# A change to a kernel

A Trainium2 kernel in raw Bass. Each change is traced through the code before it is run; then its result is given, and at the end why.

## The inputs

From the reference program:

~~~python
D_MODEL = 1024
BATCH = 1
SEQ = 1024
DEPTH = 1
GRID_W = 64
CTX_LEN = 256
D_MIX = D_MODEL
D_ATTN = D_MIX // 2
D_CONV = D_MIX - D_ATTN
HEAD_DIM = 64
N_HEADS = D_ATTN // HEAD_DIM
WIN_H = 8
WIN_W = 16
CONV_K = 3
ROPE_THETA = 10000.0
RMS_EPS = 1e-6
SPLIT_POINTS = (D_ATTN, 2 * D_ATTN, 3 * D_ATTN, 4 * D_ATTN,
                4 * D_ATTN + D_CONV, 4 * D_ATTN + 2 * D_CONV, 4 * D_ATTN + 3 * D_CONV)
D_IN = 4 * D_ATTN + 4 * D_CONV
MEM_LEN = 256
N_DIFF_HEADS = 4
DIFF_V_DIM = 2 * HEAD_DIM
N_FOX_HEADS = 8
N_MEM_HEADS = 4
MEM_HEAD_DIM = D_MODEL // N_MEM_HEADS
D_FF = 4 * D_MODEL
N_BUCKETS = 32
MAX_DISTANCE = 128
Q_BLOCK = 128
EPS = 1e-6
DIFF_QK_W = N_DIFF_HEADS * 2 * HEAD_DIM
DIFF_V_W = N_DIFF_HEADS * DIFF_V_DIM
FOX_W = N_FOX_HEADS * HEAD_DIM
IN_SPLITS = [DIFF_QK_W, DIFF_QK_W, DIFF_V_W, FOX_W, FOX_W, FOX_W, N_FOX_HEADS, D_MODEL, D_MODEL]
IN_COLS = int(sum(IN_SPLITS))
IN_OFFSETS = [int(v) for v in np.cumsum(IN_SPLITS)[:-1]]
def setup_inputs(seed=0):
    out = dict(first_inputs(seed))
    for name, value in second_inputs(seed + 1).items():
        if name != "x":
            out[name + "_2"] = value
    return out
def setup_inputs(seed=0):
    import zlib
    import numpy as np
    out = dict(_drawn_inputs(seed))
    spreads = {}
    factors = {'ctx': 3.772,
     'b_ada': 5.406,
     'q_norm_g': 8.0,
     'k_norm_g': 8.0,
     'rpb': 8.0,
     'conv_b': 8.0,
     'lambda_q1_2': 8.0,
     'lambda_k1_2': 3.299,
     'lambda_q2_2': 2.8,
     'g_subln_2': 7.045,
     'g_mix_2': 3.27,
     'g_mem_q_2': 8.0,
     'g_mem_kv_2': 8.0,
     'g_mlp_2': 8.674,
     'g_final_2': 8.732}
    for name, (base, spread) in spreads.items():
        noise = np.random.default_rng([zlib.crc32(name.encode()), seed]).standard_normal(out[name].shape)
        drawn = base * np.exp(spread * noise) if base else spread * noise
        out[name] = __import__('jax').numpy.asarray(drawn.astype(out[name].dtype))
    for name, factor in factors.items():
        out[name] = (out[name] * factor).astype(out[name].dtype)
    return out
~~~

## The kernel

This version passes the check below. Parts that the changes do not touch are left out, as marked.

~~~python
import math
from contextlib import ExitStack
import numpy as np
import concourse.bass as bass
from concourse import mybir
F = mybir.dt.float32
R = mybir.dt.float32r
ALU = mybir.AluOpType
ACT = mybir.ActivationFunctionType
AX = mybir.AxisListType
P = 128
D = 1024
T = 1024
C = 256
KT = D // P
NT = T // P
CT = C // P
BANK = 512
# ... lines 19 to 21 left out
NEG = -1.0e30
# ... lines 23 to 35 left out
FILL = {n: i for i, n in enumerate(
    ["x0", "ctx", "mix", "mem", "x1", "y", "merged", "x2", "memo", "x3"])}
NORM = {n: i for i, n in enumerate(["x0", "ctx", "mem", "x1", "x2", "x3", "final"])}
SCALED = {n: i for i, n in enumerate(["x0", "mem", "x1"])}
# ... lines 40 to 44 left out
CHUNKS = 8
V_NORM, V_MIXG, V_MEMQ, V_MEMKV, V_MLPG, V_FIN, V_BADA = 0, 8, 16, 24, 32, 40, 48
V_QG, V_KG, V_CW, V_CB, V_SUB, V_BF = 72, 73, 74, 86, 90, 91
V_SEL = V_BF + 8
V_COLS = V_SEL + 4
C_ID, C_TRI, C_ONE, C_BD = 0, 128, 256, 384
C_COLS = 512
# ... lines 52 to 55 left out
SEMS = """small_in ada_in0 ada_in1 ada_in2 ada_used ada_rows ada_turned x_in rows_in rope_in fl_in
raw_in0 raw_in1 w_hi w_split tile_done c_sig ada_step const_ready sq_ready
# ... lines 58 to 62 left out
half_done cv_step conv_done conv_out lin_evac xres_in0 xres_in1 spilled fl_proj fl_z fl_exp
fl_cum fl_out lam_step op_hi op_lo strip_in df_scores df_logits df_probs
df_inv df_comb df_pt df_pt_hi df_pt_lo df_pv df_osh df_out df_ms df_rstd df_normed df_ot df_done
# ... lines 66 to 72 stand in the diff
         "wv_done": ("fx_scores", 64), "u_copied": ("na_pt_lo", 64), "ev_read": ("fx_logits", 64),
         "a_turn": ("fx_probs", 64), "set_hi": ("fx_pt", 64), "set_lo": ("fx_pt_hi", 64),
# ... lines 75 to 81 stand in the diff
    with ctx:
        S = {n: ctx.enter_context(nc.semaphore(n)) for n in SEMS}
        S.update({n: S[old] for n, (old, _) in AGAIN.items()})
        LEFT = {n: left for n, (_, left) in AGAIN.items()}
        def alloc(stack, name, shape, dt=F):
            return stack.enter_context(nc.sbuf_tensor(name, shape, dt))
        vec = alloc(ctx, "vec", [P, V_COLS])
        con = alloc(ctx, "con", [P, C_COLS])
        mod = alloc(ctx, "mod", [P, 24, 2])
        gs = alloc(ctx, "gs", [P, KT, 2])
# ... lines 92 to 101 left out
        st = ExitStack()
# ... lines 103 to 105 left out
        act_hi = alloc(ctx, "act_hi", [P, KT, T], R)
        act_lo = alloc(ctx, "act_lo", [P, KT, T], R)
        res = alloc(ctx, "res", [P, KT, T])
        raw = alloc(ctx, "raw", [P, 2, KT, P])
        st = ExitStack()
# ... lines 111 to 113 left out
        w_hi = alloc(ctx, "w_hi", [P, 2, KT, P], R)
        w_lo = alloc(ctx, "w_lo", [P, 2, KT, P], R)
        stage = alloc(ctx, "stage", [P, 2, T])
        ps = ctx.enter_context(nc.psum_tensor("ps", [P, 8 * BANK], F))
        ident = con[:, C_ID:C_ID + P]
        tri = con[:, C_TRI:C_TRI + P]
        ones = con[:, C_ONE:C_ONE + P]
        bd64 = con[:, C_BD:C_BD + P]
        st1 = ExitStack()
        rs16 = alloc(st1, "rs16", [P, 2, NT])
        st = ExitStack()
        ada = alloc(st, "ada", [P, 4, KT, BANK])
        cond = alloc(st, "cond", [P, KT, 2])
        csig = alloc(st, "csig", [P, KT, 2])
        cond4 = alloc(st, "cond4", [P, KT, 4])
        zero = alloc(st, "zero", [P, P])
        mrow = alloc(st, "mrow", [P, 2, BANK])
        acc0b = alloc(st, "acc0b", [P, T])
        cstat = alloc(st, "cstat", [P, CT])
        st.close()
        st = ExitStack()
        gate_w = alloc(st, "gate_w", [P, 4, D])
        st.close()
        pt_hi = alloc(st1, "pt_hi", [P, PT_SLOTS, 2 * P], R)
        pt_lo = alloc(st1, "pt_lo", [P, PT_SLOTS, 2 * P], R)
        band_u1 = alloc(st1, "band_u1", [P, 14 * GRID_W])
        st = ExitStack()
        hc_hi = alloc(st, "hc_hi", [P, KT, C], R)
        hc_lo = alloc(st, "hc_lo", [P, KT, C], R)
        st.close()
        st = ExitStack()
        ctxT = alloc(st, "ctxT", [P, CT, D])
        st.close()
        st = ExitStack()
        cvr = alloc(st, "cvr", [P, 3, T])
        st.close()
        qp = alloc(st1, "qp", [P, 2, T], R)
        qr = alloc(st1, "qr", [P, 2, T], R)
        st = ExitStack()
# ... lines 153 to 155 left out
        kh = alloc(st1, "kh", [P, 2, T + C], R)
        kl = alloc(st1, "kl", [P, 2, T + C], R)
        vst = alloc(st1, "vst", [P, NT, 2, 2, HD], R)
        vct = alloc(st1, "vct", [P, CT, 2, 2, HD], R)
        band_u = [res[:, 3, 0:BAND_COLS], band_u1[:, 0:BAND_COLS]]
# ... lines 161 to 168 stand in the diff
        tA, tB, tC, tD = (res[:, j, :] for j in (4, 5, 6, 7))
        kraw, ksq, krs, vraw = (stage[:, 0, C * j:C * (j + 1)] for j in range(4))
# ... lines 171 to 174 left out
        qs = alloc(st4, "qs", [P, 2, T], R)
        va = alloc(st4, "va", [P, NT, 2, P], R)
        strip = alloc(st4, "strip", [P, T])
        pb = alloc(st4, "pb", [P, 2, T])
        p8_hi = alloc(st4, "p8_hi", [P, NT, 2 * P], R)
        p8_lo = alloc(st4, "p8_lo", [P, NT, 2 * P], R)
# ... lines 181 to 190 left out
        st = ExitStack()
        acc = alloc(st, "acc", [P, T])
        wfl = alloc(st, "wfl", [P, KT, 8])
        wfl_both = alloc(st, "wfl_both", [P, KT, 40], R)
# ... lines 195 to 201 left out
        w3 = alloc(st, "w3", [P, 3, 2, KT, P], R)
        st.close()
        dkh = alloc(st4, "dkh", [P, 2, T], R)
        dkl = alloc(st4, "dkl", [P, 2, T], R)
        st4.close()
        st = ExitStack()
        y_first = alloc(st, "y_first", [P, 2, T], R)
        gate_g = [alloc(st, "gate_g", [P, 2, T]), stage]
        y_rest = alloc(st, "y_rest", [P, 14, T], R)
# ... lines 211 to 213 left out
        st = ExitStack()
# ... lines 215 to 224 left out
        st = ExitStack()
# ... lines 226 to 237 left out
        st = ExitStack()
# ... lines 239 to 260 left out
        SETS = [(X_HI[i][h], X_LO[i][h], X_WHOLE[i][h]) for i in range(7) for h in range(2)]
# ... lines 262 to 332 left out
        negc_dram = nc.dram_tensor("negc_dram", [8, T], F).ap()
# ... lines 334 to 337 left out
        NB = {"x0": (res, T, act_hi, act_lo, acc0b), "ctx": (ctxF, C, hc_hi, hc_lo, None),
# ... lines 339 to 364 left out
        def bank(b, c0=0, c1=BANK):
            return ps[:, b * BANK + c0:b * BANK + c1]
# ... lines 367 to 382 left out
        def pv_blocks(p):
            both = [(2 + j, 2 * p + j, 0, 2 * P) for j in range(2)]
            first = [(4, 2 * p - 1, 0, P)] if p > 0 else []
            second = [(4, 2 * p + 2, P, 2 * P)] if p < NT // 2 - 1 else []
            return both + first + second
# ... lines 388 to 394 left out
        MIX_HI = [[act_hi[:, k, 0:BANK], act_hi[:, k, BANK:T]] for k in range(KT)]
# ... lines 396 to 404 left out
        def fx_o(m):
            return bank(6, 2 * P * (m % 2), 2 * P * (m % 2) + 2 * P)
# ... lines 407 to 415 stand in the diff
            sp.dma_start(vec[:, :], small).then_inc(S["small_in"], 16)
            sp.dma_start(con[:, :], consts[:, 0:C_COLS]).then_inc(S["small_in"], 16)
# ... lines 418 to 421 left out
                sp.dma_start(raw[:, idx % 2, :, :], w_stream[idx].rearrange("p (k c) -> p k c", k=KT)
                             ).then_inc(S[f"raw_in{idx % 2}"], 16)
# ... lines 424 to 451 stand in the diff
            sp.wait_ge(S["ada_in1"], 32)
            sp.dma_start(gate_c, bcast(cond_dram, D)).then_inc(S["ada_in0"], 16)
# ... lines 454 to 472 left out
            def corner_kept(n):
                sp.wait_ge(S["a_sq"], 4 * n + 1)
                sp.dma_start(a_dram[n][:, 6, :], z22).then_inc(S["kept_22"], 16)
            def plain_kept(n):
                sp.wait_ge(S["a_sq"], 4 * n + (3 if n else 4))
                sp.dma_start(a_dram[n][:, 1:5:3, :], stage[:, :, 0:BANK]).then_inc(S["kept_z"], 16)
            def turned_kept(n):
                sp.wait_ge(S["a_turn"], LEFT["a_turn"] + 4 * n + 4)
                sp.dma_start(a_dram[n][:, 0:3:2, :], sq3[:, 1, :].rearrange("p (a c) -> p a c", a=2)
                             ).then_inc(S["kept_t"], 16)
                sp.dma_start(a_dram[n][:, 3, :], z12).then_inc(S["kept_t"], 16)
                sp.dma_start(a_dram[n][:, 5, :], turn4).then_inc(S["kept_t"], 16)
            def last_turned_kept():
                sp.wait_ge(S["a_turn"], LEFT["a_turn"] + 4 * PAIRS)
                sp.dma_start(a_dram[PAIRS - 1][:, 0:3:2, :], stage[:, :, BANK:T]).then_inc(S["kept_t"], 16)
                sp.dma_start(a_dram[PAIRS - 1][:, 3:6:2, :], stage[:, :, 0:BANK]).then_inc(S["kept_t"], 16)
            def set_load(q, j):
# ... lines 490 to 495 left out
                if j == 0:
                    sp.wait_ge(S["kept_22"], LEFT["kept_22"] + 16 * (2 * q + 2))
                    sp.wait_ge(S["kept_z"], 16 * (2 * q + 2))
                    sp.wait_ge(S["kept_t"], 48 * (2 * q + 2) if q < CHUNKS - 1 else 48 * PAIRS - 16)
# ... lines 500 to 541 left out
            for c in range(2):
                x = slice(c * BANK, (c + 1) * BANK)
                for k in range(len(POOL_ROWS[c]), KT):
# ... lines 545 to 551 stand in the diff
                if in_turn:
                    pool.wait_ge(S["w_split"], 2 * h + s)
                pool.wait_ge(S[f"raw_in{s}"], 16 * h + 16)
# ... lines 555 to 742 left out
        def _(act):
# ... lines 744 to 753 left out
            def norm_rms(name):
                r, w, b = NORM[name], NB[name][1], STAT_BANK[name]
                act.wait_ge(S["ss_ready"], r + 1)
                nc.scalar.activation(rt[:, 8 * (r % 2):8 * (r % 2) + w // P], bank(b, 0, w // P), ACT.Sqrt,
                                     bias=eps[:, 0:1], scale=1.0 / D).then_inc(S["rms_ready"], 1)
            def norm_hi(name, meanwhile={}, buf=stage):
                r, f = SCALED[name], FILL[name]
                w, hi = NB[name][1:3]
                for k in range(KT):
                    for other in meanwhile.get(k, []):
                        other()
                    act.wait_ge(S["scaled"], 8 * r + k + 1)
                    if shift(name, k) is None:
                        nc.scalar.activation(hi[:, k, :], buf[:, k % 2, 0:w], ACT.Copy
                                             ).then_inc(S["hi_ready"], 1)
                    else:
                        nc.scalar.activation(hi[:, k, :], buf[:, k % 2, 0:w], ACT.Identity,
                                             bias=shift(name, k)).then_inc(S["hi_ready"], 1)
            def gained_hi(name, k):
                nc.scalar.activation(act_hi[:, k, :], res[:, k, :], ACT.Copy, scale=gain(name, k)
                                     ).then_inc(S["hi_ready"], 1)
            act.wait_ge(S["small_in"], 48)
            nc.scalar.activation(csig[:, :, :], cond[:, :, :], ACT.Sigmoid).then_inc(S["c_sig"], 1)
# ... lines 777 to 786 stand in the diff
                nc.scalar.activation(act_lo_f[:, k, :], res[:, k, :], ACT.Square).then_inc(S["sq_ready"], 1)
            def cond_kept():
                act.wait_ge(S["c_sig"], 2)
                act.dma_start(cond_dram.rearrange("k p -> p k"), cond4[:, :, 0], allow_slow_non_contiguous=True
                              ).then_inc(S["ada_in1"], 16)
            for k in range(KT):
# ... lines 793 to 798 stand in the diff
                                     ).then_inc(S["sq_ready" if t == 0 else "ss_ready"], 8 if t == 0 else 1)
            def ctx_rms():
                act.wait_ge(S["sq_ready"], 16)
                act.wait_ge(S["ss_ready"], 2)
                nc.scalar.activation(rt[:, 8:8 + CT], cstat[:, :], ACT.Sqrt, bias=eps[:, 0:1], scale=1.0 / D
                                     ).then_inc(S["rms_ready"], 1)
            def ctx_gained(k):
# ... lines 806 to 813 stand in the diff
                act.wait_ge(S["ctx_scaled"], 13 + 4 * a)
                nc.scalar.activation(hc_hi[:, 4 * a:4 * a + 4, :], ctxF[:, 4 * a:4 * a + 4, :], ACT.Copy
# ... lines 816 to 819 left out
            def mix_pair(i, last_pair, first=False):
# ... lines 821 to 824 left out
                def head_rms(n):
                    act.wait_ge(S["qk_ss"], 2 * i + (n + 1))
                    nc.scalar.activation(hr[:, n, :], bank(2 * n, 0, 2 * NT), ACT.Sqrt, bias=eps[:, 0:1],
# ... lines 828 to 835 left out
                act.wait_ge(S["ada_in1"], 32)
# ... lines 837 to 848 left out
                nc.scalar.activation(krs, bank(6, C, 2 * C), ACT.Sqrt, bias=eps[:, 0:1],
# ... lines 850 to 881 left out
                def exp_unit(u):
# ... lines 883 to 885 left out
                    nc.scalar.activation(stage[:, u % 2, 0:w], stage[:, u % 2, 0:w], ACT.Exp,
                                         bias=nm[:, u % 2:u % 2 + 1], scale=-1.0,
# ... lines 888 to 1042 left out
            nc.scalar.activation(ef[:, :, :], ef[:, :, :], ACT.Ln, bias=one[:, 0:1]).then_inc(S["fl_exp"], 1)
# ... lines 1044 to 1073 left out
            def mix_pass(i, last_pass):
# ... lines 1075 to 1078 left out
                act.dma_start(strip[:, :], strip_t[bass.ds(i, 1)].rearrange("o p c -> (o p) c")
                              ).then_inc(S["strip_in"], 16)
# ... lines 1081 to 1112 left out
                def exp_map(u, m):
# ... lines 1114 to 1116 left out
                    nc.scalar.activation(buf[:, u % 2, 0:n], buf[:, u % 2, 0:n], ACT.Exp,
                                         bias=nm[:, c:c + 1], scale=-1.0,
# ... lines 1119 to 1160 left out
                for a in range(2):
                    row = negc_dram[bass.ds(2 * i + a, 1), :]
                    act.dma_start(nck[a], row.to_broadcast([P, T])).then_inc(S["fx_ck_in"], 16)
# ... lines 1164 to 1169 left out
                def exp_fox(u):
# ... lines 1171 to 1173 left out
                    nc.scalar.activation(stage[:, u % 2, 0:n], stage[:, u % 2, 0:n], ACT.Exp,
                                         bias=nm[:, u % 2:u % 2 + 1], scale=-1.0,
# ... lines 1176 to 1284 left out
            def q_half(h, src):
                n, c, x = h // 4, h // 2 % 2, slice((h % 2) * BANK, (h % 2 + 1) * BANK)
                if n >= 2:
                    act.wait_ge(S["mm_scores"], 8 * (n - 1))
# ... lines 1289 to 1296 left out
            def row_hi(k):
                act.wait_ge(S["mm_out"], 2 * (k // 2) + 2)
                act.wait_ge(S["tile_done"], T_MQ + 8)
                nc.scalar.activation(act_hi[:, k, :], res[:, k, :], ACT.Copy).then_inc(S["band_step"], 1)
            def half_out(g):
# ... lines 1302 to 1307 left out
                else:
                    act.wait_ge(S["tile_done"], T_MQ + 8)
                    nc.scalar.activation(act_hi[:, 6:8, x], src, ACT.Copy).then_inc(S["hi_ready"], 7 if g == 6 else 1)
# ... lines 1311 to 1413 left out
            def squared(n, c):
                z = ((z22, z11, z21, z12) if n else (z22, z11, z12, z21))[c]
                act.wait_ge(S["a_relu"], 4 * n + c + 1)
                nc.scalar.activation(z, z, ACT.Square).then_inc(S["a_sq"], 1)
            def set_high(q, j):
                hi, _, whole = SETS[7 * (q % 2) + j]
# ... lines 1420 to 1482 left out
            def final_rms(c):
                act.wait_ge(S["ss_ready"], r + 1 + c)
                nc.scalar.activation(rt[:, 8 * (r % 2) + 4 * c:8 * (r % 2) + 4 * c + 4], bank(6 + c, 0, 4), ACT.Sqrt,
                                     bias=eps[:, 0:1], scale=1.0 / D).then_inc(S["rms_ready"], 1)
            def wide(c):
                act.wait_ge(S["spread_again"], LEFT["spread_again"] + c + 1)
                nc.scalar.activation(wide_rstd[c], bank(6 + c), ACT.Copy).then_inc(S["rstd_wide"], 1)
            def pool_row_out(c, k):
                x = slice(c * BANK, (c + 1) * BANK)
                act.wait_ge(S["y_scaled"], LEFT["y_scaled"] + len(POOL_ROWS[0]) * c + POOL_ROWS[c].index(k) + 1)
                act.dma_start(y_t[:, k, x], res[:, k, x]).then_inc(S["y_out"], 16)
# ... lines 1494 to 1512 left out
        def _(dve):
# ... lines 1514 to 1535 left out
            def norm_scale(name, buf=stage, meanwhile={}):
                src, w, hi, lo, _ = NB[name]
# ... lines 1538 to 1563 left out
            nc.vector.memset(eps[:, :], EPS).then_inc(S["const_ready"], 1)
            nc.vector.memset(one[:, :], 1.0)
            nc.vector.memset(zero[:, :], 0.0).then_inc(S["const_ready"], 1)
            dve.wait_ge(S["small_in"], 48)
            nc.vector.tensor_scalar(out=qg8[:, :], in0=vec[:, V_QG:V_QG + 1], scalar1=0.125, scalar2=None,
                                    op0=ALU.mult).then_inc(S["const_ready"], 1)
            nc.vector.tensor_scalar(out=subg[:, :], in0=vec[:, V_SUB:V_SUB + 1], scalar1=1.0 - LAMBDA_INIT,
                                    scalar2=None, op0=ALU.mult).then_inc(S["const_ready"], 1)
            nc.vector.memset(cond4[:, :, 2:4], 0.0)
# ... lines 1573 to 1589 stand in the diff
                if k >= 2:
                    dve.wait_ge(S["lo_ready"], k - 1)
                nc.vector.scalar_tensor_tensor(out=stage[:, k % 2, :], in0=res[:, k, :], scalar=gain("x0", k),
                                               in1=ps[:, 6 * BANK:8 * BANK], op0=ALU.mult, op1=ALU.mult
                                               ).then_inc(S["scaled"], 1)
            def x_low(k):
                dve.wait_ge(S["hi_ready"], k + 1)
                nc.vector.scalar_tensor_tensor(out=act_lo[:, k, :], in0=stage[:, k % 2, :], scalar=shift("x0", k),
                                               in1=act_hi[:, k, :].bitcast(F), op0=ALU.add, op1=ALU.subtract
# ... lines 1599 to 1602 left out
            for k in range(2, KT):
                accumulate("x0", k, act_lo_f[:, k, :])
            dve.drain().then_inc(S["acc_done"], 8)
# ... lines 1606 to 1613 stand in the diff
                x_low(k)
                x_low(k + 1)
# ... lines 1616 to 1619 left out
            def ctx_normed():
                dve.wait_ge(S["rows_in"], 32)
                dve.wait_ge(S["rstd_spread"], NORM["ctx"] + 1)
                rstd = bank(STAT_BANK["ctx"], 0, C).rearrange("p (o t) -> p o t", o=1).to_broadcast([P, 4, C])
# ... lines 1624 to 1631 left out
            def gate_sum(m):
                dve.wait_ge(S["ada_in0"], 16 * 10)
                nc.vector.tensor_tensor_reduce(out=GATE_W[m], in0=GATE_W[m], in1=gate_c, scale=1.0,
                                               scalar=vec[:, V_BADA + 16 + m:V_BADA + 17 + m], op0=ALU.mult,
                                               op1=ALU.add, accum_out=mod[:, 16 + m, 0:1]).then_inc(S["ada_step"], 1)
            def mixed_lo(k, src=None):
                dve.wait_ge(S["hi_ready"], 8 * FILL["mix"] + OUT_ROWS.index(k) + 1)
                nc.vector.tensor_tensor(act_lo[:, k, :], res[:, k, :] if src is None else src,
                                        act_hi[:, k, :].bitcast(F), ALU.subtract).then_inc(S["lo_ready"], 1)
            def mix_pair(i, last_pair, gates={}):
                def head_rstd(n, sq):
# ... lines 1643 to 1645 left out
                    nc.vector.tensor_copy(sq.rearrange("p (t d) -> p t d", d=HD),
                                          hr[:, n, :].rearrange("p (t o) -> p t o", o=1)
                                          .to_broadcast([P, 2 * NT, HD])).then_inc(S["qk_rstd"], 1)
# ... lines 1649 to 1720 left out
                def logits(u):
                    a, qt = divmod(u, NT)
                    _, nl, col0 = window(qt)
# ... lines 1724 to 1820 left out
                for a in range(2):
                    nc.vector.tensor_copy(rb[:, :, a, :], rs16[:, a, :].rearrange("p (t o) -> p t o", o=1)
                                          .to_broadcast([P, NT, HD])).then_inc(S["na_tail"], 1)
# ... lines 1824 to 1838 left out
            mix_pair(0, False, {"keys": [0, 1, 2], "spread": [3, 4, 5], 2: [6], 7: [7]})
# ... lines 1840 to 1846 left out
            nc.vector.tensor_tensor(cv_y, cv_x, cv_y, ALU.mult).then_inc(S["conv_done"], 1)
            mixed_lo(7, cv_y)
# ... lines 1849 to 1855 stand in the diff
                dve.wait_ge(S["acc_done"], 2 * i + (8 * r + s))
                ac = NB[norm][4]
                nc.vector.tensor_tensor(ac[:, :], ac[:, :], SQUARES[norm][:, s, :], ALU.add
                                        ).then_inc(S["acc_done"], 1)
            def residual_tile(name, T0, gated, s, i):
# ... lines 1861 to 1865 left out
                if gated:
                    gate = mod[:, bass.ds(16 + 2 * i + s, 1), 0:1].rearrange("p a b -> p (a b)")
# ... lines 1868 to 1877 left out
            def gained_lo(name, k):
                dve.wait_ge(S["hi_ready"], 8 * FILL[name] + k + 1)
                nc.vector.scalar_tensor_tensor(out=act_lo[:, k, :], in0=res[:, k, :], scalar=gain(name, k),
                                               in1=act_hi[:, k, :].bitcast(F), op0=ALU.mult, op1=ALU.subtract
# ... lines 1882 to 1927 left out
            both = bank(2, 0, 40 * NT).rearrange("p (t h) -> p t h", h=40)
            nc.vector.tensor_tensor(zf[:, :, :], both[:, :, 0:8],
                                    vec[:, V_BF:V_BF + 8].rearrange("p (o h) -> p o h", o=1)
                                    .to_broadcast([P, NT, 8]), ALU.add).then_inc(S["fl_z"], 1)
            dve.wait_ge(S["fl_z"], 3)
            nc.vector.tensor_tensor(zf[:, :, :], both[:, :, 32:40], zf[:, :, :], ALU.add).then_inc(S["fl_z"], 1)
# ... lines 1934 to 1978 left out
            def mix_pass(i, last_pass):
# ... lines 1980 to 2001 left out
                dve.wait_ge(S["strip_in"], 16 * i + 32)
# ... lines 2003 to 2052 left out
                def blocks_normed(b0, b1, n, half):
# ... lines 2054 to 2056 left out
                    nc.vector.tensor_tensor(o2[:, b0:b1, :], o2[:, b0:b1, :],
                                            ms8[:, b0:b1].rearrange("p (t o) -> p t o", o=1)
                                            .to_broadcast([P, b1 - b0, P]), ALU.mult).then_inc(S["df_normed"], 1)
# ... lines 2060 to 2119 left out
                for a in range(2):
                    nc.vector.tensor_copy(frb[:, :, a, :], rsf[:, a, :].rearrange("p (t o) -> p t o", o=1)
                                          .to_broadcast([P, NT, HD])).then_inc(S["fx_tail"], 1)
# ... lines 2123 to 2172 left out
            def row_logits(u):
                dve.wait_ge(S["mm_scores"], u + 1 if u < 24 else u + 2 - u % 2)
# ... lines 2175 to 2269 left out
            def evacuate(n, step):
# ... lines 2271 to 2284 left out
                elif step == 3:
                    dve.wait_ge(S["wv_done"], done(n, 4))
                    dve.wait_ge(S["kept_z"], 16 * n)
                    nc.vector.scalar_tensor_tensor(out=z11, in0=bank(b0), scalar=0.0, in1=sp3[:, 0:BANK], op0=ALU.max,
                                                   op1=ALU.mult).then_inc(S["a_relu"], 1)
# ... lines 2290 to 2292 left out
                else:
                    dve.wait_ge(S["wv_done"], done(n, 6))
                    dve.wait_ge(S["kept_t"], 48 * n)
                    nc.vector.tensor_tensor(z12, u_sum, bank(b0 + 3), ALU.subtract).then_inc(S["ev_read"], 1)
            def relu(n, out, z, ready):
                c = BANK if out is z12 or out is z22 else 0
                dve.wait_ge(S["ev_read"], LEFT["ev_read"] + ready)
                nc.vector.scalar_tensor_tensor(out=out, in0=z, scalar=0.0, in1=sp3[:, c:c + BANK], op0=ALU.max,
                                               op1=ALU.mult).then_inc(S["a_relu"], 1)
            def turned(n):
                dve.wait_ge(S["a_sq"], 4 * n + 4)
# ... lines 2304 to 2309 left out
            def last_turned(step):
                n, a = PAIRS - 1, LEFT["a_turn"] + 4 * (PAIRS - 1)
                if step == 0:
                    dve.wait_ge(S["a_sq"], 4 * n + 4)
# ... lines 2314 to 2318 left out
                else:
                    dve.wait_ge(S["kept_z"], 16 * PAIRS)
# ... lines 2321 to 2406 left out
            for m in range(4 * CHUNKS):
# ... lines 2408 to 2417 left out
                if m == 2:
                    dve.wait_ge(S["kept_t"], 48 * (PAIRS - 1))
# ... lines 2420 to 2487 left out
            def final_scale(c, k):
                x = slice(c * BANK, (c + 1) * BANK)
                nc.vector.scalar_tensor_tensor(out=res[:, k, x], in0=res[:, k, x], scalar=gain("final", k),
                                               in1=bank(4 + c), op0=ALU.mult, op1=ALU.mult).then_inc(S["y_ready"], 1)
# ... lines 2492 to 2505 left out
        def _(pe):
            def mm3(out, wh, wl, xh, xl, start, stop, onto=False):
                nc.tensor.matmul(out, wh, xh, start=start, stop=False, skip_group_check=onto)
                nc.tensor.matmul(out, wh, xl, start=False, stop=False, skip_group_check=onto)
                return nc.tensor.matmul(out, wl, xh, start=False, stop=stop, skip_group_check=onto)
# ... lines 2511 to 2528 left out
            def project_half(s, b0, c):
                x = slice(c * BANK, (c + 1) * BANK)
                for k in range(KT):
                    last = mm3(bank(b0 + c), w_hi[:, s, k, :], w_lo[:, s, k, :], act_hi[:, k, x], act_lo[:, k, x],
# ... lines 2533 to 2543 left out
            def spread(name):
                w, r, b = NB[name][1], NORM[name], STAT_BANK[name]
                pe.wait_ge(S["rstd_ready"], r + 1)
                for t in range(w // P):
                    j = 8 * (r % 2) + t
                    last = nc.tensor.transpose(ps[:, b * BANK + t * P:b * BANK + (t + 1) * P],
                                               rt[:, j:j + 1].to_broadcast([P, P]), ident)
                last.then_inc(S["rstd_spread"], 1)
            def cleared(b):
# ... lines 2553 to 2585 stand in the diff
                                   k == KT - 1)
# ... lines 2587 to 2608 stand in the diff
            def context_keys(i, s=0):
                pe.wait_ge(S["hc_in"], 32 * i + 32)
                return project(s, 6, hc_hi, hc_lo, C, ready=filled("ctx"))
# ... lines 2612 to 2619 left out
            def neighbourhood(i, last_pair, first=False):
# ... lines 2621 to 2627 left out
                def head_spread(n, sq, b0):
                    pe.wait_ge(S["qk_rstd"], 4 * i + (2 * n + 2))
                    for t in range(NT):
                        last = nc.tensor.transpose(ps[:, b0 * BANK + t * P:b0 * BANK + (t + 1) * P],
                                                   sq[:, t * P:(t + 1) * P], ident)
# ... lines 2633 to 2685 left out
                def scores(u):
                    a, qt = divmod(u, NT)
                    key0, nl, _ = window(qt)
# ... lines 2689 to 2765 left out
            def linear_pair(name, T0, operand, i, ready=None, last=False):
                L = LINEAR[name]
                hi, lo = (MIX_HI, MIX_LO) if name == "out" else (act_hi, act_lo)
                for s in range(2):
                    tile_ready(2 * i + (T0 + s))
                    pe.wait_ge(S["lin_evac"], 2 * i + (10 * L + s + 1))
                    if last and s == 1:
                        project(s, 2 * s, act_hi, act_lo, T, range(0, 4), whole=False).then_inc(S["act_read"], 1)
                        project(s, 2 * s, act_hi, act_lo, T, range(4, 8), first=False).then_inc(S["tile_done"], 1)
# ... lines 2775 to 2820 left out
            def forget(k):
                filled("x1")(k)
                for c in range(2):
                    x = slice(c * BANK, (c + 1) * BANK)
                    if k == KT - 1:
                        nc.tensor.matmul(ps[0:8, x], wfl_both[:, k, 0:8], act_lo[:, k, x], start=False, stop=False,
                                         skip_group_check=True)
# ... lines 2828 to 2867 left out
            rows = logf[:, :, :].rearrange("p t h -> p (t h)")
# ... lines 2869 to 2887 left out
            def mix_pass(i, last_pass):
                t0 = 10 * i + T_MIX
                ob = 10 * i + 1
                def turned(base, c):
# ... lines 2892 to 3075 left out
            for c in range(2):
# ... lines 3077 to 3079 left out
                else:
                    project(c, 2 * c, act_hi, act_lo, T).then_inc(S["tile_done"], 1)
# ... lines 3082 to 3095 left out
            def scores(u):
# ... lines 3097 to 3111 left out
                last.then_inc(S["mm_scores"], 1)
# ... lines 3113 to 3167 left out
            def product(n, i, ks, x_hi, x_lo, ready=None):
# ... lines 3169 to 3172 left out
                for k in ks:
# ... lines 3174 to 3176 left out
                    nc.tensor.matmul(out, hi[:, w], x_hi(k), start=(not onto and k == 0), stop=False,
                                     skip_group_check=onto)
# ... lines 3179 to 3183 left out
                for k in ks:
                    w = slice(k * P, (k + 1) * P)
                    last = nc.tensor.matmul(out, lo[:, w], x_hi(k), start=False, stop=(k == ks[-1]),
                                            skip_group_check=onto)
# ... lines 3188 to 3216 left out
            def output_product(m, i):
# ... lines 3218 to 3224 left out
                hi, lo, _ = SETS[7 * (q % 2) + i]
# ... lines 3226 to 3234 left out
            def final_spread(c, b, sent):
                r = NORM["final"]
                for t in range(4):
                    j = 8 * (r % 2) + 4 * c + t
                    last = nc.tensor.matmul(bank(b, t * P, (t + 1) * P), rt[:, j:j + 1].to_broadcast([P, P]), ident,
                                            start=True, stop=True)
                last.then_inc(S[sent], 1)
            def keep_busy(n):
                hi, _, _ = SETS[7 * ((CHUNKS - 1) % 2) + 6]
                w = w_slot(W_HI, PAIRS + 4 * CHUNKS - 1, 6)
                for _ in range(n):
# ... lines 3246 to 3256 left out
            final_spread(0, 6, "spread_again")
# ... lines 3258 to 3260 left out
            final_spread(1, 7, "spread_again")
def _tiles(w, cols=P):
    n = w.shape[1] // cols
    return w.reshape(KT, P, n, cols).transpose(2, 1, 0, 3).reshape(n, P, KT * cols)
def _cols(v):
    return v.reshape(-1, P).T
def _feature_major(a):
# ... lines 3268 to 3274 stand in the diff
    ones = np.ones((P, P))
    bd = np.kron(np.eye(2), np.ones((HD, HD)))
    return np.concatenate([ident, tri, ones, bd], 1).astype(np.float32)
# ... lines 3278 to 3288 left out
def _by_columns(x):
    return x.reshape(GRID_H, GRID_W, -1).transpose(1, 0, 2).reshape(T, -1)
# ... lines 3291 to 3294 left out
def _place_rpb(rpb):
    near = np.concatenate([rpb, np.full((8, 15, 1), NEG, rpb.dtype)], 2)
    near = np.concatenate([near, np.full((8, 1, 32), NEG, rpb.dtype)], 1)
    cq, r = (v.reshape(-1, 1) for v in np.divmod(np.arange(P), GRID_H))
    first = np.clip(r - 4, 0, GRID_H - 8)
    def placed(n_cols, shift, inside):
        ck, rk = (v.reshape(1, -1) for v in np.divmod(np.arange(n_cols * GRID_H), GRID_H))
# ... lines 3302 to 3306 left out
def _place_rel(rel_bias):
    rows = np.full((4, T + P - 1), NEG, rel_bias.dtype)
    rows[:, :T] = rel_bias[_buckets(T)[::-1]].T
    return rows[:, np.arange(P - 1, -1, -1)[:, None] + np.arange(T)]
_OUT = "out_0_dram"
def kernel(**inputs):
# ... lines 3313 to 3349 left out
    ins = dict(x_t=x_t, ctx_t=ctx_t, ctx_r=ctx_r, mem_t=mem_t, cond_t=cond_t, small=small, lam4=lam4,
               consts=_constants(), rope=_rope(),
               band_t=_place_rpb(a["rpb"][0]), strip_t=_place_rel(a["rel_bias_2"]), w_fl=w_fl,
               w_ada=_modulation(a["w_ada"][0]),
# ... lines 3354 to 3366 left out
~~~

## The check

Each version is built for the chip and then run in the instruction-level simulator with its race detector on. The run must end, and the outputs must be finite and agree with the reference within bounds. A version can fail by a data race, a semaphore race, a deadlock, NaN or inf, wrong values, a read of memory that it has not written, or a refusal by the build. The simulator fills memory that was never written with NaN and refuses most reads of bytes that still belong to an earlier tile.

## Change 1, to the kernel above

~~~diff
--- before.py
+++ after.py
@@ -66,7 +66,7 @@
 fx_ck_in fx_bias_m fx_scores fx_cmax fx_logits fx_probs fx_pt fx_pt_hi fx_pt_lo
 fx_pv fx_osh fx_out fx_tail fx_ot fx_done gate_copied gate_out0 gate_out1 mg_sig mg_step mq_split_hi
 mq_split_lo kv_hi kv_lo kv_out kv_in x_rest mm_scores mm_max mm_probs mm_norm mm_pt mm_pt_hi mm_pt_lo mm_pv mm_out rstd_copied act_read
-a_relu a_sq kept_z kept_t x_next y_ready y_out
+a_relu a_sq kept_z kept_t x_next y_ready ada_next
 issued""".split()
 AGAIN = {"xw_sum": ("na_scores", 64), "xw_hi": ("na_cmax", 64), "xw_lo": ("na_logits", 64),
          "wv_sum": ("na_probs", 64), "wv_hi": ("na_pt", 64), "wv_lo": ("na_pt_hi", 64),
@@ -75,7 +75,7 @@
          "set_in0": ("fx_pt_lo", 64), "set_in1": ("df_scores", 64), "set_in2": ("df_logits", 64),
          "set_in3": ("df_probs", 64), "wv_late": ("mm_pt_hi", 32), "kept_22": ("mm_norm", 64), "set_in4": ("fx_bias_m", 64), "set_in5": ("na_pv", 32), "xw_half": ("lam_step", 4),
          "rstd_wide": ("mm_pt", 32), "y_scaled": ("mm_probs", 32),
-         "spread_again": ("mm_scores", 32), "set_in6": ("x_next", 16)}
+         "spread_again": ("mm_scores", 32), "set_in6": ("x_next", 16), "y_out": ("ada_next", 16)}
 def program(nc, x_t, ctx_t, ctx_r, mem_t, cond_t, small, lam4, consts, rope, band_t, strip_t,
             w_fl, w_ada, w_gate, w_stream, y_t):
     ctx = ExitStack()
@@ -161,8 +161,10 @@
         rope_sb = alloc(st1, "rope_sb", [P, 2, T])
         st1.close()
         ADA_SLOT = [ada[:, 1], ada[:, 2], ada[:, 0], ada[:, 3]]
-        ADA_OUT = [0, 1, 5, 5]
-        ADA_IN = ["ada_in0", "ada_in1", "ada_in2", "strip_in"]
+        ADA_OUT = [0, 2, 1, 5, 5]
+        TURNED = [4, 3, 4, 4, 4]
+        ADA_PART = [(0, 0, 1), (0, 1, 1), (1, 0, 2), (2, 0, 2), (3, 0, 2)]
+        ADA_IN = ["ada_in0", "ada_next", "ada_in1", "ada_in2", "strip_in"]
         gate_c = res[:, 0, :]
         GATE_W = [gate_w2[:, 0], gate_w2[:, 1], gate_w[:, 3], gate_w[:, 2], gate_w[:, 1], gate_w[:, 0],
                   res[:, 1, :], res[:, 2, :]]
@@ -407,9 +409,12 @@
         FOX_STEPS = {False: [2, 2, 3, 1, 3, 1, 3, 1, 2, 2, 3, 1, 3, 1, 0, 0],
                      True: [1, 1, 2, 0, 2, 0, 3, 1, 2, 1, 2, 1, 2, 2, 4, 4]}
         FOX_GATE = {False: {1: 4, 5: 5, 9: 6, 13: 7}, True: {3: 4, 8: 5, 13: 6, 15: 7}}
-        def turned_rows(n, m):
-            i = 8 * (m // 2) + 2 * n + m % 2
-            return bank(4, 4 * i, 4 * i + 4)
+        def ada_columns(n):
+            _, r, rows = ADA_PART[n]
+            return slice(2 * P * r, 2 * P * (r + rows))
+        def turned_rows(n, row, a):
+            i = 8 * a + row
+            return bank(TURNED[n], 4 * i, 4 * i + 4)
         block = ctx.enter_context(nc.Block())
         @block.sync
         def _(sp):
@@ -424,28 +429,31 @@
             def gate_load(m):
                 sp.dma_start(GATE_W[m], w_gate[m]).then_inc(S["ada_in0"], 16)
             def ada_load(n):
-                sp.dma_start(ADA_SLOT[n], w_ada[n].rearrange("p (k c) -> p k c", k=KT)).then_inc(S[ADA_IN[n]], 16)
+                c, x = ADA_PART[n][0], ada_columns(n)
+                sp.dma_start(ADA_SLOT[c][:, :, x], w_ada[c].rearrange("p (k c) -> p k c", k=KT)[:, :, x]
+                             ).then_inc(S[ADA_IN[n]], 16)
             sp.dma_start(res[:, 0:2, :], x_t[:, 0:2, :]).then_inc(S["x_in"], 16)
             sp.dma_start(res[:, 2:4, :], x_t[:, 2:4, :]).then_inc(S["x_next"], 16)
             sp.dma_start(res[:, 4:6, :], x_t[:, 4:6, :]).then_inc(S["kv_in"], 16)
             sp.dma_start(res[:, 6:8, :], x_t[:, 6:8, :]).then_inc(S["x_rest"], 16)
             tile_load(0)
             ada_load(0)
+            ada_load(1)
             tile_load(1)
-            ada_load(1)
             ada_load(2)
             ada_load(3)
-            sp.wait_ge(S["ada_used"], 1)
+            ada_load(4)
+            sp.wait_ge(S["ada_used"], 2)
             sp.dma_start(ctxT[:, :, :], ctx_r).then_inc(S["rows_in"], 16)
             sp.wait_ge(S["rows_in"], 16)
-            sp.wait_ge(S["ada_used"], 2)
+            sp.wait_ge(S["ada_used"], 3)
             sp.dma_start(ctxF[:, :, :], ctx_t).then_inc(S["rows_in"], 16)
             tile_load(2)
             tile_load(3)
-            sp.wait_ge(S["ada_used"], 3)
+            sp.wait_ge(S["ada_used"], 4)
             for m in range(2, 6):
                 gate_load(m)
-            sp.wait_ge(S["ada_used"], 4)
+            sp.wait_ge(S["ada_used"], 5)
             for m in range(2):
                 gate_load(m)
             sp.wait_ge(S["scaled"], 3)
@@ -545,7 +553,7 @@
                     ready += 1
                     sp.wait_ge(S["y_ready"], ready)
                     sp.dma_start(y_t[:, k, x], res[:, k, x]).then_inc(S["y_out"], 16)
-            sp.wait_ge(S["y_out"], 32 * KT)
+            sp.wait_ge(S["y_out"], LEFT["y_out"] + 32 * KT)
         @block.gpsimd
         def _(pool):
             def split(h, s, free=True, in_turn=False):
@@ -777,10 +785,11 @@
             act.wait_ge(S["const_ready"], 1)
             nc.scalar.activation(rsum[:, 0:1], eps[:, :], ACT.Sqrt)
             def ada_row(n):
+                c, x = ADA_PART[n][0], ada_columns(n)
                 act.wait_ge(S["ada_used"], n + 1)
-                if n >= 2:
+                if n >= 3:
                     act.wait_ge(S["ada_turned"], n - 1)
-                nc.scalar.activation(mrow[:, n % 2, :], bank(ADA_OUT[n]), ACT.Copy
+                nc.scalar.activation(mrow[:, c % 2, x], bank(ADA_OUT[n], x.start, x.stop), ACT.Copy
                                      ).then_inc(S["ada_rows"], 1)
             def x0_square(k):
                 act.wait_ge(S[("x_in", "x_next", "kv_in", "x_rest")[k // 2]], 16)
@@ -793,6 +802,7 @@
                 x0_square(k)
             norm_rms("x0")
             ada_row(0)
+            ada_row(1)
             def ctx_square(t):
                 act.wait_ge(S["rows_in"], 16)
                 nc.scalar.activation(ctxT[:, t, :], ctxT[:, t, :], ACT.Square, accum_out=cstat[:, t:t + 1]
@@ -806,8 +816,8 @@
                 act.wait_ge(S["ctx_scaled"], 1 if k < 4 else 9)
                 nc.scalar.activation(ctxF[:, k, :], ctxF[:, k, :], ACT.Identity, bias=shift("ctx", k),
                                      scale=gain("ctx", k)).then_inc(S["ctx_scaled"], 1)
-            norm_hi("x0", {2: [lambda: ada_row(1), cond_kept], 4: [lambda: ada_row(2)],
-                           6: [lambda: ada_row(3), lambda: ctx_square(0), lambda: ctx_square(1), ctx_rms]})
+            norm_hi("x0", {2: [lambda: ada_row(2), cond_kept], 4: [lambda: ada_row(3)],
+                           6: [lambda: ada_row(4), lambda: ctx_square(0), lambda: ctx_square(1), ctx_rms]})
             for k in range(KT):
                 ctx_gained(k)
             for a in range(2):
@@ -1573,17 +1583,19 @@
             dve.wait_ge(S["c_sig"], 1)
             nc.vector.tensor_tensor(cond4[:, :, 0:2], cond[:, :, :], csig[:, :, :], ALU.mult).then_inc(S["c_sig"], 1)
             def modulation(n):
-                k = slice(2 * n, 2 * n + 2)
+                c, r, rows = ADA_PART[n]
+                k0 = 2 * c + r
+                k = slice(k0, k0 + rows)
                 both = mod[:, 0:16, :].rearrange("p (a k) c -> p a k c", a=2)[:, :, k, :]
-                rows = bank(4, 0, 64).rearrange("p (a k c) -> p a k c", a=2, c=4)[:, :, k, 0:2]
+                turned = bank(TURNED[n], 0, 64).rearrange("p (a k c) -> p a k c", a=2, c=4)[:, :, k, 0:2]
                 bias = (vec[:, V_BADA:V_BADA + 16].rearrange("p (a k o) -> p a k o", a=2, o=1)[:, :, k, :]
-                        .to_broadcast([P, 2, 2, 2]))
+                        .to_broadcast([P, 2, rows, 2]))
                 dve.wait_ge(S["ada_turned"], n + 1)
-                nc.vector.tensor_tensor(both, rows, bias, ALU.add).then_inc(S["ada_step"], 1)
+                nc.vector.tensor_tensor(both, turned, bias, ALU.add).then_inc(S["ada_step"], 1)
                 dve.wait_ge(S["ada_step"], 2 * n + 1)
-                nc.vector.scalar_tensor_tensor(out=gs[:, k, :], in0=mod[:, 8 + 2 * n:10 + 2 * n, :], scalar=1.0,
+                nc.vector.scalar_tensor_tensor(out=gs[:, k, :], in0=mod[:, 8 + k0:8 + k0 + rows, :], scalar=1.0,
                                                in1=vec[:, V_NORM:V_NORM + 8].rearrange("p (m o) -> p m o", o=1)[:, k, :]
-                                               .to_broadcast([P, 2, 2]), op0=ALU.add, op1=ALU.mult
+                                               .to_broadcast([P, rows, 2]), op0=ALU.add, op1=ALU.mult
                                                ).then_inc(S["ada_step"], 1)
                 dve.wait_ge(S["ada_step"], 2 * n + 2)
             def x_scaled(k):
@@ -1606,8 +1618,10 @@
             norm_rstd("x0")
             dve.wait_ge(S["rstd_spread"], 1)
             for k in range(0, KT, 2):
-                modulation(k // 2)
+                modulation(k // 2 + (k > 0))
                 x_scaled(k)
+                if k == 0:
+                    modulation(1)
                 x_scaled(k + 1)
                 if k == 6:
                     norm_rstd("ctx")
@@ -1849,7 +1863,7 @@
             mixed_lo(3)
             nc.vector.memset(acc[:, :], 0.0)
             dve.drain()
-            dve.wait_ge(S["ada_step"], 16)
+            dve.wait_ge(S["ada_step"], 18)
             def add_square(name, norm, s, i):
                 r = NORM[norm]
                 dve.wait_ge(S["sq_ready"], 2 * i + (8 * r + s + 1))
@@ -2553,33 +2567,38 @@
                 nc.tensor.matmul(bank(b), zero[:, :], con[:, 0:BANK], start=True, stop=True)
             def ada_plain(n):
                 pe.wait_ge(S[ADA_IN[n]], 16)
+                c, x = ADA_PART[n][0], ada_columns(n)
                 for k in range(KT):
                     j = 32 * (k % 4)
-                    last = nc.tensor.matmul(ps[j:j + 4, ADA_OUT[n] * BANK:(ADA_OUT[n] + 1) * BANK], cond4[:, k, :],
-                                            ADA_SLOT[n][:, k, :], start=False, stop=(k >= 4), skip_group_check=True,
-                                            tile_position=(0, j))
+                    last = nc.tensor.matmul(ps[j:j + 4, ADA_OUT[n] * BANK + x.start:ADA_OUT[n] * BANK + x.stop],
+                                            cond4[:, k, :], ADA_SLOT[c][:, k, x], start=False, stop=(k >= 4),
+                                            skip_group_check=True, tile_position=(0, j))
                 last.then_inc(S["ada_used"], 1)
-            def clock_kept(n):
+            def clock_kept(n, b=3):
                 for _ in range(n):
-                    nc.tensor.matmul(bank(3), ident, con[:, 0:BANK], start=True, stop=True)
+                    nc.tensor.matmul(bank(b), ident, con[:, 0:BANK], start=True, stop=True)
             def turn_rows(n):
                 pe.wait_ge(S["ada_rows"], n + 1)
-                for m in range(4):
-                    last = nc.tensor.matmul(turned_rows(n, m), mrow[:, n % 2, m * P:(m + 1) * P],
-                                            vec[:, V_SEL:V_SEL + 4], start=True, stop=True)
+                c, r0, rows = ADA_PART[n]
+                for r in range(r0, r0 + rows):
+                    for a in range(2):
+                        last = nc.tensor.matmul(turned_rows(n, 2 * c + r, a),
+                                                mrow[:, c % 2, (2 * r + a) * P:(2 * r + a + 1) * P],
+                                                vec[:, V_SEL:V_SEL + 4], start=True, stop=True)
                 last.then_inc(S["ada_turned"], 1)
             pe.wait_ge(S["small_in"], 48)
             pe.wait_ge(S["const_ready"], 2)
-            for b in (0, 1, 5):
+            for b in (0, 1, 2, 5):
                 cleared(b)
-            clock_kept(12)
+            clock_kept(11)
             sum_squares("x0")
-            spread("x0")
             pe.wait_ge(S["c_sig"], 2)
             ada_plain(0)
+            spread("x0")
             turn_rows(0)
-            clock_kept(2)
             ada_plain(1)
+            turn_rows(1)
+            clock_kept(2, 0)
             def first_rows(s, ks):
                 for k in ks:
                     last = project(s, 2 - 2 * s, act_hi, act_lo, T, [k], filled("x0") if s == 0 else None, k == 0,
@@ -2587,22 +2606,23 @@
                 return last
             tile_ready(T_ATT)
             first_rows(0, [0])
-            turn_rows(1)
+            ada_plain(2)
             tile_ready(T_ATT + 1)
             first_rows(1, [0])
-            ada_plain(2)
+            turn_rows(2)
             first_rows(0, [1])
-            turn_rows(2)
+            ada_plain(3)
             first_rows(1, [1])
+            turn_rows(3)
+            first_rows(0, [2])
             cleared(ADA_OUT[3])
-            ada_plain(3)
-            first_rows(0, [2])
-            turn_rows(3)
+            ada_plain(4)
             first_rows(1, [2])
+            turn_rows(4)
             first_rows(0, [3])
             first_rows(1, [3])
             first_rows(0, range(4, 6))
-            pe.wait_ge(S["ada_step"], 8)
+            pe.wait_ge(S["ada_step"], 10)
             spread("ctx")
             first_rows(0, range(6, KT)).then_inc(S["tile_done"], 1)
             first_rows(1, range(4, KT)).then_inc(S["half_done"], 2)
@@ -3268,7 +3288,7 @@
     return np.ascontiguousarray(a.T.reshape(KT, P, -1).transpose(1, 0, 2))
 def _modulation(w):
     w = w[:, :2 * D].reshape(KT, P, 2, 4, 2, P)
-    return w.transpose(3, 1, 0, 2, 4, 5).reshape(4, P, -1)
+    return w.transpose(3, 1, 0, 4, 2, 5).reshape(4, P, -1)
 def _constants():
     ident = np.eye(P)
     tri = np.triu(np.ones((P, P)))
~~~

### Trace

1. Hunks in order.
- SEMS and AGAIN: a new semaphore `ada_next`, with `y_out` becoming a reuse of it at 16.
- ADA tables: five parts, `ADA_OUT = [0, 2, 1, 5, 5]`, `TURNED = [4, 3, 4, 4, 4]`, `ADA_PART`, and five `ADA_IN` names.
- `ada_columns` and `turned_rows`: the columns of a part, and the 4-wide groups in bank 4 or 3.
- SP: `ada_load` takes a column slice; five loads; the `ada_used` thresholds rise by one; the last `y_out` wait gains `LEFT`.
- ACT: `ada_row` takes a slice of `mrow[:, c % 2]`; five calls.
- DVE: `modulation(n)` handles one or two rows; order 0, x0, 1, x1, then 2, 3, 4; the `ada_step` threshold goes from 16 to 18.
- PE: `ada_plain`, `clock_kept(n, b)`, `turn_rows` and the whole start sequence change; the `ada_step` wait goes from 8 to 10.
- Host: `_modulation` transposes row before half.

2. Semaphore reuse. `ada_next` receives 16 from `ada_load(1)`, and `ada_plain(1)` waits for 16. `y_out` starts at 16 and the final wait asks for `LEFT["y_out"] + 32 * KT` = 272. The output DMAs come long after. The count agrees: 16 row-halves times 16 is 256.

3. Do the columns agree with the new host layout? `w.transpose(3, 1, 0, 4, 2, 5)` gives column = 256r + 128a + c inside a chunk. `ada_columns(0)` is 0:256, part 1 is 256:512 and parts 2 to 4 are 0:512. `turn_rows` reads `(2 * r + a) * P` and writes group 8a + 2c + r. `modulation` reads the same group by `(a k c)` with k = 2c + r. For part 3, c = 2, so the rows are 4 and 5. The shapes `[P, 2, rows, 2]` match on all three operands.

4. `mrow` reuse. Parts 0 and 1 fill the two halves of `mrow[:, 0]`; part 2 fills `mrow[:, 1]`. `ada_row(3)` overwrites slot 0 after `ada_turned` >= 2, and `ada_row(4)` overwrites slot 1 after `ada_turned` >= 3. Those values mean that parts 0 and 1, then part 2, have been turned, so the slots are safe.

5. Slot overlays on SP. The `ctxT` load now waits for `ada_used` >= 2, which covers both readers of `ADA_SLOT[0]`. The following thresholds 3, 4 and 5 each move by one part. They stay aligned with slots 1, 2 and 3.

6. Part 0 through bank 0: `ada_plain(0)` adds onto the cleared bank, ACT reads after `ada_used` >= 1, and `turn_rows(0)` waits for `ada_rows` >= 1. `clock_kept(2, 0)` overwrites bank 0 only afterwards on PE, so the ACT read is already finished.

7. Part 1 through banks 2 and 3. `cleared` now includes bank 2. ACT reads bank 2 columns 256:512, and `turn_rows(1)` waits for `ada_rows` >= 2 before `first_rows(0, [0])` can write bank 2. `clock_kept(11)` wrote bank 3 earlier on the same PE queue; the Trainium skill's TensorE page says matmuls complete in program order.
Can `first_rows(0, [0])` write bank 3 while DVE reads the turned rows? It takes `filled("x0")`, whose body is left out; in `forget` it alone precedes a use of `act_lo`. If it waits for `lo_ready`, then `x_low(0)` comes after `modulation(1)` on DVE, whose closing `ada_step` >= 4 wait shows the bank 3 read done. No fault is shown by printed lines here.

8. Bank 4 against DVE. `turn_rows(2)` writes bank 4 after `ada_rows` >= 3. `ada_row(2)` stands at k = 2 of `norm_hi`, behind the `scaled` >= 2 wait for k = 1. That scale follows `modulation(0)` and `modulation(1)`. So the bank 4 read of part 0 has ended.

9. Part 2 through bank 1. The PE order is `first_rows(0, [0])`, `ada_plain(2)`, `tile_ready(T_ATT + 1)`, `first_rows(1, [0])`, `turn_rows(2)`. `ADA_OUT[2]` is 1, so `ada_plain(2)` leaves its four row strips in bank 1, and ACT reads `bank(ADA_OUT[2], 0, 512)` after `ada_used` >= 3.
Which banks does `first_rows(1, [0])` write? It calls `project(s, 2 - 2 * s, act_hi, act_lo, T, [k], ...)`. With s = 1 the base bank is 0, and width T = 1024 fp32 columns needs two banks of 512, so banks 0 and 1. `k == 0` makes this the opening product, which starts the groups.

10. Does any wait hold that write back until ACT has read bank 1? The ready argument is `filled("x0") if s == 0 else None`, so s = 1 has no fill wait. `tile_ready(T_ATT + 1)` concerns the weight tile split by the Pool engine, whose printed waits are on `w_split` and `raw_in`, not on `ada_rows`. The wait `ada_rows` >= 3 is inside `turn_rows(2)`, which comes after the write. In the removed text `turn_rows(1)`, the wait for the old bank 1 reader, preceded `first_rows(1, [0])`.

11. Running it: PE finishes `ada_plain(2)` and raises `ada_used` to 3. ACT may then begin the copy out of bank 1. PE, in the same moment, goes on with products into bank 0 and bank 1. The read and the write share bank 1 in all quadrants, with no semaphore between them. The Trainium skill's PSUM page says a TensorE write and a ScalarE read on one bank and quadrant raise a collision, and that the hardware does not arbitrate. If PE wins, the copy also takes projection sums in place of modulation rows.

12. Is there a deadlock instead? `ada_row(2)` needs `ada_used` 3 and `hi_ready` progress that part 1 already allows; `turn_rows(2)` then passes. Parts 3 and 4 use bank 5: `turn_rows(3)` precedes `cleared(ADA_OUT[3])`, so that reader is protected. `spread("ctx")` waits for `ada_step` >= 10, equal to five modulations of two steps, and DVE's 18 equals 10 plus 8 gate sums. No cycle appears.

13. Weighing: the layout, counts, slots and banks 0, 2, 4 and 5 hold, and bank 3 rests on an unseen `filled`. The write of bank 1 by `first_rows(1, [0])` against the ACT read in `ada_row(2)` is unordered on every schedule. It should be met before wrong values reach the output. The forecast is a race report on PSUM bank 1.

Verdict before the run: it fails with a data race (chance of passing: 5 in 100).

### Result

The version failed with a data race.

~~~text
PsumBankConflict: PSUM bank conflict (core 0): Activation READ(ps) and the earlier PE WRITE(ps) both use PSUM bank 1, partitions 0-31, and nothing orders them: the earlier instruction is PE instruction #73 and engine Activation is only synchronized with PE instructions through #67.
Prior Instruction I-9927 :  PE Matmult out=[dt.float32@ps_set+512:[[4096, 128], [1, 512]]] in=[dt.float32r@act_hi_set+512:[[8192, 128], [1, 512]], dt.float32r@w_lo_set+1024:[[2048, 128], [1, 128]]] start_tensor_calc=False stop_tensor_calc=False tile_size=(128, 128) tile_position=(0, 0) 
Current Instruction I-2401 : ACT Activation wait:S[ada_used]>=3 out=[dt.float32@mrow_set+512:[[1024, 128], [1, 512]]] in=[dt.float32@ps_set+512:[[4096, 128], [1, 512]], 0, 1, 0] func=ActivationFunctionType.Copy  update:S[ada_rows]++1
~~~

## Trying a fix

Steps 9 to 11 found it. PE #73, `ps` offset 512, is bank 1, written from weight slot 1 (`w_lo` offset 1024) by `first_rows(1, [0])`. The ACT read with `ada_used` >= 3 is `ada_row(2)`. `turn_rows(2)` already holds the missing `ada_rows` >= 3 wait, so it must come first.

~~~diff
--- before.py
+++ after.py
@@ -2609,6 +2609,6 @@
             ada_plain(2)
             tile_ready(T_ATT + 1)
+            turn_rows(2)
             first_rows(1, [0])
-            turn_rows(2)
             first_rows(0, [1])
             ada_plain(3)
~~~

PE now waits for `ada_rows` >= 3 before it opens banks 0 and 1, so the bank 1 copy has ended. `ada_row(2)` needs only `ada_used` >= 3 and two scaled rows, none of which needs the delayed products, so no cycle arises. Bank 4 stays ordered through `scaled` >= 2, and counts are unchanged. The remaining risk is bank 3, whose protection rests on the left-out body of `filled`; it likely waits for `lo_ready`. Chance of passing: 88 in 100.

The patched version passed the check.

The pass confirms that the bank 1 write now follows the ACT copy, by a wait the code already had. The patch cures the fault in the simulator; it was not run on a chip. It gives up the overlap of `first_rows(1, [0])` with that copy. "It must come first" is too strong: another bank for part 2, with its own clearing, could serve. That `filled` waits for `lo_ready` stays a guess.

## Why change 1 failed

The deciding rule is that two engines may not use one PSUM bank and quadrant with nothing that orders them. It is in the Trainium skill's PSUM page and in the message. By that page a chip could be harmed too, where the two accesses overlap: a collision error and wrong data (not run).

In the passing kernel bank 1 held the old part 1, and `turn_rows(1)`, waiting for `ada_rows` >= 2, stood before `first_rows(1, [0])`.

The trace in hindsight. Steps 9 to 11 decided it, and the run confirms step 10, though that step could not see the body of `tile_ready`. Step 12 is loosely worded: it says that `ada_row(2)` needs "`hi_ready` progress", while its own wait is `ada_used` >= 3, placed behind `scaled` >= 2, and ACT itself raises `hi_ready` there. The no-cycle finding stands. Step 7 rested on the left-out `filled`. The patched version keeps that bank 3 arrangement and passes, which settles the doubt in the simulator only.

To carry over. When a change moves a staging part to another PSUM bank or moves the wait after it, list the matmuls that PE issues between the staging write and the wait for its reader, and work out the banks each one writes.
